# A change to a kernel

A Trainium2 kernel in raw Bass. Each change is traced through the code before it is run; then its result is given, and at the end why.

## The inputs

From the reference program:

~~~python
D_MODEL = 1024
BATCH = 1
SEQ = 512
DEPTH = 2
DEC_BATCH = 8
DEC_SEQ = 4
PAST_LEN = 1024
PAGE_SIZE = 128
N_BRANCH = 4
D_BR = D_MODEL // N_BRANCH
HEAD_DIM = 64
N_HEADS = D_BR // HEAD_DIM
CONV_W = 3
POOL_WINDOWS = (2, 4, 8, 16)
POOL_GROUP = D_BR // len(POOL_WINDOWS)
POOL_CTX = max(POOL_WINDOWS) - 1
RANK_W = D_MODEL // 16
RANK_A = D_MODEL // 16
RANK_G = D_MODEL // 8
D_CONV_IN = 3 * D_BR
D_RWKV_IN = 3 * D_BR + RANK_W + RANK_A + RANK_G
D_POOL_IN = D_BR
D_SB_IN = 3 * D_BR
D_IN = D_CONV_IN + D_RWKV_IN + D_POOL_IN + D_SB_IN
IN_SPLITS = (D_CONV_IN, D_CONV_IN + D_RWKV_IN, D_CONV_IN + D_RWKV_IN + D_POOL_IN)
RWKV_SPLITS = (D_BR, 2 * D_BR, 3 * D_BR, 3 * D_BR + RANK_W, 3 * D_BR + RANK_W + RANK_A)
D_FF = ((8 * D_MODEL // 3 + 127) // 128) * 128
N_MOD = 9
SB_BLOCK = 128
SB_BIAS_INIT = -8.0
EPS = 1e-6
LNX_EPS = 64e-5
kernel_name = 'hybrid_conv_rwkv7_pool_stickbreak_step'
~~~

The reference program's inputs, by name, type and shape:

~~~text
x_prompt: float32 [1, 512, 1024]
x_sample: float32 [8, 4, 1024]
c_prompt: float32 [1, 1024]
c_sample: float32 [8, 1024]
cache_k: float32 [2, 80, 128, 4, 64]
cache_v: float32 [2, 80, 128, 4, 64]
page_table: int32 [8, 8]
state_conv: float32 [2, 8, 2, 256]
state_shift: float32 [2, 8, 1024]
state_wkv: float32 [2, 8, 4, 64, 64]
state_pool: float32 [2, 8, 15, 256]
ada_w: float32 [2, 1024, 9216]
ada_b: float32 [2, 9216]
norm_g: float32 [2, 3, 1024]
w_ffn_up: float32 [2, 2, 1024, 5632]
w_ffn_down: float32 [2, 2, 2816, 1024]
w_in: float32 [2, 1024, 2816]
conv_w: float32 [2, 3, 256]
rwkv_mu: float32 [2, 1024]
rwkv_w0: float32 [2, 256]
rwkv_w2: float32 [2, 64, 256]
rwkv_a0: float32 [2, 256]
rwkv_a2: float32 [2, 64, 256]
rwkv_g2: float32 [2, 128, 256]
rwkv_k_k: float32 [2, 256]
rwkv_k_a: float32 [2, 256]
rwkv_r_k: float32 [2, 256]
rwkv_lnx_g: float32 [2, 256]
rwkv_lnx_b: float32 [2, 256]
pool_w: float32 [2, 4, 64, 64]
pool_scale: float32 [2, 256]
q_norm_g: float32 [2, 64]
k_norm_g: float32 [2, 64]
sb_bias: float32 [2, 4]
w_gate: float32 [2, 4, 1024, 1024]
w_branch: float32 [2, 4, 256, 1024]
w_out: float32 [2, 1024, 1024]
~~~

## The kernel

This version passes the check below. Parts that the changes do not touch are left out, as marked.

~~~python
from contextlib import ExitStack
import numpy as np
import concourse.bass as bass
from concourse import mybir
F32 = mybir.dt.float32
I32 = mybir.dt.int32
ALU = mybir.AluOpType
ACT = mybir.ActivationFunctionType
P = 128
D_MODEL, DEPTH = 1024, 2
KT = D_MODEL // P
TP, NSEQ, TD = 512, 8, 4
TS = NSEQ * TD
T = TP + TS
HALF = T // 2
NTT = TP // P
D_BR, HD, NH = 256, 64, 4
FF = 2816
FT = FF // P
DOWN_K = FT // 2
D_IN = 2816
NIN = D_IN // P
# ... lines 23 to 28 left out
PANEL = 2048
# ... lines 30 to 50 left out
    for at, m in ((IDENT, i == j), (ONES, i >= 0), (BLK, same(HD)), (TRI, i >= j), (CAUS, i < j)):
        c[:, at:at + P] = m
    for at, m in ((M16U, same(16) & (i < j)), (M16L, same(16) & (i > j)),
                  (E32L, same(32) & ~same(16) & (i > j)), (E64L, same(64) & ~same(32) & (i > j)),
                  (SU64, i < j), (LE64, i <= j), (ID64, i == j)):
# ... lines 56 to 75 left out
ADAB, NG, MU, CW, W0, A0, KK_, KA, RK, LG, LB, PSC, QN, KN, SBB = (
# ... lines 77 to 84 left out
NLP = SBR + 1
# ... lines 86 to 96 left out
CHUNK = 4
assert ADA_FIRST + ADA_UP == 9 * CHUNK
PAIRS = 10
# ... lines 100 to 112 stand in the diff
PAIR_ACT = {n: i + 1 for i, n in enumerate(("first_a", "first_b", "gate1_a", "gate1_b", "gate2_a", "gate2_b"))}
PAIR_DVE = {n: i + 1 for i, n in enumerate(
# ... lines 115 to 128 left out
DOWN_CHUNKS = ((0, 4), (4, 4), (8, 3))
DOWN = 4 * len(DOWN_CHUNKS)
SEVEN = ("down0", "out", "down1")
SEVEN_CHUNKS = (DOWN_CHUNKS, ((0, 4),), DOWN_CHUNKS)
STAGES = [([] if l else [("ada", ADA_FIRST, ADA_FIRST)]) +
          [("up0", FT, FT), ("down0", DOWN, DOWN), ("in", 11, 44),
           ("gate", 24, 2 * FILLS), ("gate_b", 8, 8), ("out", 4, 4),
# ... lines 136 to 140 left out
LOAD0, PART0 = [{} for _ in range(DEPTH)], [{} for _ in range(DEPTH)]
LOADS = PARTS = 0
for _l in range(DEPTH):
# ... lines 144 to 150 left out
def unit_of(stage, i):
    return UNIT0[stage] + i
# ... lines 153 to 155 left out
def last_part(l, stage, n):
# ... lines 157 to 160 left out
    elif stage == "gate":
        k = n // 2 * 8 + 7 + n % 2
# ... lines 163 to 169 stand in the diff
    def upto(self, layer, n):
        return layer * (self.per_layer * self.unit) + (n * self.unit + self.credit)
def build(nc, xT, cT, cst_d, lp_d, pages_d, w_ada, w_up, w_down, w_in, w_gate, w_branch, w_out,
          cache_d, o_y, o_k, o_v, o_conv, o_shift, o_wkv, o_pool):
    ctx = ExitStack()
    with ctx:
        def sb(name, shape, dt=F32):
            return ctx.enter_context(nc.sbuf_tensor(name, shape, dt))
        def signal(name, per_layer, credit=0, unit=1):
            return Signal(ctx.enter_context(nc.semaphore(name)), per_layer, credit, unit)
        x = sb("x", [P, KT, T])
        u = sb("u", [P, KT, T])
        proj = sb("proj", [P, NIN, T])
        y = sb("y", [P, KT, T])
        ring = sb("ring", [P, R, PANEL])
        masked_room = sb("masked_room", [P, 16 * P])
        cst = sb("cst", [P, NCST])
        lp = sb("lp", [P, NLP])
        mod = sb("mod", [P, 72, 9])
        mod_a = sb("mod_a", [P, 24, 9])
        csil = sb("csil", [P, KT, 32])
# ... lines 191 to 210 left out
        cache, at = carve(0, 4, 4, 256)
# ... lines 212 to 244 left out
        at = CR
        Bt, at = carve(at, 2, P)
        ARt, _ = carve(at, 2, 2, P)
        At, at = carve(at, 2, P)
        Rt, at = carve(at, 2, P)
        Kt_, at = carve(at, 2, P)
        Bp, at = carve(at, 2, P)
        Kp, at = carve(at, 2, P)
        mat0 = at
        MA, at = carve(at, 4, CH)
        MB, at = carve(at, 4, CH)
        MC, at = carve(at, 4, CH)
        MD, at = carve(at, 4, CH)
        ME, at = carve(at, 4, CH)
        MF, at = carve(at, 4, CH)
        ET32, at = carve(at, 4, CH)
# ... lines 261 to 266 left out
        e1, at = carve(0, 2, T)
        e3, at = carve(at, 2, T)
        e2, at = carve(at, 2, T)
        sig_d, at = carve(at, 2, HALF)
        prod_d, at = carve(at, HALF)
# ... lines 272 to 291 left out
        hid_sums = (ws[:, 0:15 * HALF].rearrange("p (s n) -> p s n", n=HALF),
                    u[:, :, :].rearrange("p a (b n) -> p (a b) n", n=HALF),
# ... lines 294 to 299 stand in the diff
        in7, in4 = wsum1[:, 0:2], wsum1[:, 2:4]
        in7, in4 = (v.rearrange("p (s a) (b k) m -> p s a b k m", s=2, b=2) for v in (in7, in4))
# ... lines 302 to 307 left out
        ps = ctx.enter_context(nc.psum_tensor("ps", [P, 8, 512], F32))
        def inner_room(v, i):
            return v[:, i // 2, 0, i % 2]
        def inner_tok(t, i):
# ... lines 312 to 314 left out
            v = proj[:, 20 + n // 2, HALF * (n % 2):HALF * (n % 2) + HALF] if n < 4 else \
# ... lines 316 to 354 left out
        def settled(bank=None):
            if bank is None:
                nc.vector.memset(pause_col(), 0.0)
            else:
                nc.tensor.matmul(ps[:, bank, 0:1], cst[:, ONES:ONES + P], cst[:, 0:1], start=True, stop=True)
        def col(at, n=1):
            return lp[:, at:at + n]
# ... lines 362 to 373 left out
        x_half_loaded = [signal(f"x_half_{i}_loaded", 0, unit=16) for i in range(2)]
# ... lines 375 to 377 left out
        kv_stored = signal("kv_stored", 2, unit=16)
        wkv_stored = signal("wkv_stored", 3, credit=16, unit=16)
        y_stored = signal("y_stored", 0, unit=16)
# ... lines 381 to 386 stand in the diff
        pr_pool = signal("pair_weight_sums", 2 * POOL_PAIRS)
        in_sums = signal("inner_token_sums", 2 * 12)
        mod_done = signal("mod_chunks", 9)
        mod_act = signal("mod_copies", 9)
# ... lines 391 to 403 left out
        wi_pe = signal("block_products", UNITS * 7)
        dn_act = signal("seven_scalar", 3 * 4)
        dn_dve = signal("seven_vector", 3 * 4 * 7)
# ... lines 407 to 416 left out
        merge_done = signal("merged", 8)
# ... lines 418 to 465 left out
        def _(sp_):
            sp_.dma_start(csil[:, :, :], cT).then_inc(cond_loaded.sem, 16)
            for i in range(2):
                sp_.dma_start(x[:, 4 * i:4 * i + 4, :], xT[:, 4 * i:4 * i + 4, :]).then_inc(x_half_loaded[i].sem, 16)
            def source(stage, l, i, s):
                if stage == "ada":
                    return w_ada[l * 36 + i]
                if stage in ("up0", "up1"):
                    f = int(stage[-1])
                    return w_up[l * (2 * FT) + f * FT + i]
                if stage.startswith("down"):
                    at = l * (2 * DOWN) + (i + (DOWN if stage == "down1" else 0))
# ... lines 478 to 480 left out
                if stage.startswith("gate"):
                    first = 12 if stage == "gate_b" else 0
                    return (w_branch if i % 2 else w_gate)[l * 16 + (first + i // 2)]
                return w_out[l * 4 + i]
            def cache_loads(l, turn):
                for n in (4 * turn + 2, 4 * turn + 3):
                    numbers = [page_number(sp_, n, pg) for pg in range(4)]
                    sp_.wait_ge(cache_used.sem, cache_used.upto(l, n - 3))
                    for pg in range(4):
                        sp_.dma_start(cache[:, n % 4, pg, :], page(l, n, numbers[pg]))\
                            .then_inc(cache_loaded[n % 4].sem, 16)
            def side_load(l, f, r, k):
# ... lines 493 to 499 stand in the diff
                sp_.wait_ge(wkv_stored.sem, wkv_stored.upto(l, 0))
                for stage, n, _ in STAGES[l]:
                    for i in range(n):
                        number = load_number(l, stage, i)
                        s = number % R
                        width = (1536 if stage.startswith("down") and i % 3 == 2 else
                                 512 if stage.startswith("gate") and i % 2 else PANEL)
# ... lines 507 to 514 stand in the diff
                                sp_.dma_start(cst[:, MASKS:NCST], cst_d[:, MASKS:NCST]).then_inc(mask_loaded.sem, 16)
                            sp_.dma_start(lp[:, NVEC:NLP], lp_d[l][:, NVEC:NLP]).then_inc(lp_rest_loaded.sem, 16)
                        if stage == "in" and i == 4:
                            if l == 0:
                                sp_.wait_ge(pages_loaded.sem, 16)
                            sp_.wait_ge(x_done.sem, x_done.upto(l, 8))
                        for turn in TURNS_AT.get((stage, i), ()):
                            cache_loads(l, turn)
                        if number >= R:
# ... lines 524 to 529 stand in the diff
                                for k in range(1, CHUNK):
                                    side_load(l, f, r, k)
                            if r + 1 <= PAIRS:
                                side_load(l, f, r + 1, 0)
            for p in range(3):
                sp_.wait_ge(x_done.sem, x_done.upto(DEPTH - 1, 16 + 2 * p + 2))
                sp_.dma_start(o_y[:, 2 * p:2 * p + 2, :], x[:, 2 * p:2 * p + 2, :]).then_inc(y_stored.sem, 16)
            for done, tile in ((23, 7), (24, 6)):
                sp_.wait_ge(x_done.sem, x_done.upto(DEPTH - 1, done))
                sp_.dma_start(o_y[:, tile, :], x[:, tile, :]).then_inc(y_stored.sem, 16)
            sp_.wait_ge(y_stored.sem, 5 * 16)
            sp_.wait_ge(stored.sem, stored.upto(DEPTH, 0))
            sp_.wait_ge(kv_stored.sem, kv_stored.upto(DEPTH, 0))
            sp_.wait_ge(wkv_stored.sem, wkv_stored.upto(DEPTH, 0))
        @block.gpsimd
        def _(pool):
            pool.dma_start(pages[:, :], pages_d).then_inc(pages_loaded.sem, 16)
            pool.wait_ge(pages_loaded.sem, 16)
            for l in range(DEPTH):
# ... lines 549 to 556 left out
                def block_sums(stage, place, unit, n):
# ... lines 558 to 564 left out
                    elif l or unit >= 2:
                        pool.wait_ge(wi_pe.sem, wi_pe.upto(l, 7 * (unit - 2) + 7))
# ... lines 567 to 579 left out
                def inner_sums(f, r, name, to, top, low):
                    nc.gpsimd.tensor_tensor(to[0], low[:, 0:2], low[:, 2:4], ALU.add).then_inc(pr_pool.sem, 1)
                    nc.gpsimd.tensor_tensor(to[2], top[:, 0:2], low[:, 0:2], ALU.subtract).then_inc(pr_pool.sem, 1)
                    pair_sums(pool, l, f, r, name + "s1")
                    nc.gpsimd.tensor_tensor(to[1], to[0], top[:, 0:2], ALU.subtract).then_inc(pr_pool.sem, 1)
                    pair_sums(pool, l, f, r, name + "s2")
                    nc.gpsimd.tensor_tensor(to[3], top[:, 2:4], to[1], ALU.subtract).then_inc(pr_pool.sem, 1)
                def inner_token_sums(f, t, in_place):
# ... lines 588 to 598 left out
                    else:
                        used = up_product(1, ("M6", "M7", "M4")[t - 1])
                        pool.wait_ge(t_sums.sem, t_sums.upto(l, 4 * f + 4))
                        pool.wait_ge(wi_pe.sem, wi_pe.upto(l, 7 * unit_of(f"up{f}", 0) + used))
                        nc.gpsimd.tensor_tensor(rooms[2], block(2, 1), block(0, 1), ALU.subtract).then_inc(in_sums.sem, 1)
                def pair_block_sums(f, r):
                    blocks = pair_blocks(f, r)
                    if r == 1:
                        pool.wait_ge(wi_pe.sem, wi_pe.upto(l, 7 * unit_of(f"up{f}", 0) + up_product(0, "M3")))
# ... lines 608 to 621 left out
                    if r == 1:
                        pool.wait_ge(wi_pe.sem, wi_pe.upto(l, 7 * unit_of(f"up{f}", 0) + up_product(1, "M3")))
# ... lines 624 to 668 left out
        def _(pe_):
            def mm(out, lhsT, rhs, start=True, stop=True, skip=False):
                return nc.tensor.matmul(out, lhsT, rhs, start=start, stop=stop, skip_group_check=skip)
            def cmat(at, n=P, rows=P):
                return cst[0:rows, at:at + n]
            def tile(b, w, c0, rhs, k0=0, nk=KT, ks=256, first=True, last=True):
                for k in range(nk):
                    for hf in range(2):
                        m = mm(ps[:, 2 * b + hf, 0:HALF], w[:, k * ks + c0:k * ks + c0 + P],
# ... lines 678 to 680 left out
            def keep_clock(n, bank):
                for _ in range(n):
                    mm(ps[:, bank, 0:MASKS], cmat(ONES), cst[:, 0:MASKS])
            def panel(l, stage, i):
                return panel_wait(pe_, l, stage, i)
            def sum_squares(l, n):
# ... lines 687 to 690 left out
                for step, k in enumerate((0, 6, 7)):
# ... lines 692 to 695 left out
                    for hf in range(2):
                        m = mm(ps[:, SUM_BANK[n] + hf, 0:HALF], cmat(ONES), squares(k)[:, hf * HALF:hf * HALF + HALF],
                               start=step == 0, stop=step == 2)
# ... lines 699 to 711 stand in the diff
            def side_modulation(l, f, r, k):
                chunk = chunk_of(l, f, r)
# ... lines 714 to 719 stand in the diff
                for c in range(2):
                    m = nc.tensor.transpose(ps[:, 7, c * P:c * P + P], turned_mod[:, c * P:c * P + P],
                                            cmat(IDENT))
                m.then_inc(mod_pe.sem, 1)
# ... lines 724 to 733 stand in the diff
                            pe_.wait_ge(const_loaded.sem, 16)
                            sum_squares(l, 0)
                        modulation(l, ring[:, panel(l, "ada", n), :], n, part)
                        if n % CHUNK == CHUNK - 1:
                            turn_modulation(l, n // CHUNK)
                    keep_clock(4, 5)
                def pair(r):
                    rooms = [load_number(l, f"up{f}", 2 * r + a) % R for a in range(2)]
                    def plain(bank, w, v, first, done):
                        for k in range(4):
                            m = mm(ps[:, bank, 0:HALF], w(k), v(k), start=first and k == 0, stop=k == 3, skip=True)
                        m.then_inc(done.sem, 1)
# ... lines 746 to 749 left out
                    def inner(bank, at, w, v, first=True):
                        for k in range(2):
                            m = mm(ps[:, bank, QUARTER * at:QUARTER * at + QUARTER], w(k), v(k),
# ... lines 753 to 778 left out
                    before = chunk_of(l, f, r - 1)
# ... lines 780 to 828 left out
                def product(bank, w, v, first, frees=False, u0=None):
# ... lines 830 to 835 left out
                    m.then_inc(wi_pe.sem, 1)
                for q in range(SINGLE):
# ... lines 838 to 849 left out
                    if q == 0:
                        panel(l, f"up{f}", q)
                        product(bx, w(0, 0), tok(0, 0), True, u0=0)
                        if l == f == 0:
                            keep_clock(3, 5)
# ... lines 855 to 862 left out
                        pe_.wait_ge(wi_act.sem, wi_act.upto(l, 3 * unit + 1))
                        product(bx, w(4, 0), tok(4, 0), False)
# ... lines 865 to 871 stand in the diff
                    product(by, w(4, P), ts_(3), False)
                    pe_.wait_ge(wi_dve.sem, wi_dve.upto(l, 6 * unit + 3))
# ... lines 874 to 877 left out
            def seven(l, d):
                f, chunks, half_rows = d // 2, SEVEN_CHUNKS[d], (DOWN_K, 4, DOWN_K)[d]
                def free_bank(p, j):
                    before = 7 * p + j - 8
                    if before >= 0:
                        p0, j0 = divmod(before, 7)
                        if j0 == 0:
                            pe_.wait_ge(dn_act.sem, dn_act.upto(l, 4 * d + p0 + 1))
                        else:
                            drained = (0, 1, 2, 3, 4, 6, 7)[j0]
                            pe_.wait_ge(dn_dve.sem, dn_dve.upto(l, 28 * d + 7 * p0 + drained))
                    elif d == 1:
                        if j == 0:
                            pe_.wait_ge(gb_dve.sem, gb_dve.upto(l, 20))
# ... lines 892 to 900 stand in the diff
                        pair_dve(pe_, l, f, PAIRS, "4.7")
                    else:
                        pair_dve(pe_, l, f, PAIRS, "c12_a" if j == 3 else "c12_b")
                for p in range(4):
                    for c, (k0, n) in enumerate(chunks):
                        place = len(chunks) * p + c
                        unit = unit_of(SEVEN[d], place)
# ... lines 908 to 912 left out
                        def tok(half, n0):
                            return lambda k: proj[:, half * half_rows + k0 + k, n0:n0 + HALF]
# ... lines 915 to 918 left out
                        def product(j, w, v, frees=False):
# ... lines 920 to 926 left out
                            m.then_inc(wi_pe.sem, 1)
                        panel(l, SEVEN[d], place)
                        if d == 1:
                            pe_.wait_ge(merge_done.sem, merge_done.upto(l, 4))
# ... lines 931 to 947 left out
            def last_gates(l, fill):
                def product(bank, w, v, first, frees=False):
# ... lines 950 to 953 left out
                    m.then_inc(wi_pe.sem, 1)
                for p in range(4):
# ... lines 956 to 991 left out
                    if p:
                        pe_.wait_ge(merge_done.sem, merge_done.upto(l, 2 * p))
                    else:
                        pe_.wait_ge(fill_sum.sem, fill_sum.upto(l, FILLS))
                    sb = panel(l, "gate_b", 2 * p + 1)
# ... lines 997 to 999 left out
            for l in range(DEPTH):
                if l == 0:
# ... lines 1002 to 1008 stand in the diff
                        if n % 4 == 0:
                            panel(l, "in", j)
                        if n >= 2:
                            pe_.wait_ge(in_done.sem, in_done.upto(l, n - 1))
                        if n == 2:
                            wait_u(l, 1, 16)
                            pe_.wait_ge(us_done.sem, us_done.upto(l, 2))
                        for k in range(KT):
                            if n == 0:
                                wait_u(l, 1, k + 1)
                            m = mm(ps[:, 4 + n % 2, 0:HALF], ring[:, load_number(l, "in", j) % R,
# ... lines 1020 to 1028 stand in the diff
                halves_in(12, 13)
                pe_.wait_ge(qk_ms.sem, qk_ms.upto(l, 1))
                tile(0, cmat(BLK), 0, sqk, 3, 1).then_inc(qk_sum.sem, 1)
                pe_.wait_ge(in_done.sem, in_done.upto(l, 12))
                for tt in range(4):
                    for ft in range(2):
                        nc.tensor.transpose(ps[:, 2 + tt // 2, (tt % 2) * 256 + ft * P:(tt % 2) * 256 + ft * P + P],
                                            proj[:, P_V + ft, tt * P:tt * P + P], cmat(IDENT))
                for ft in range(2):
                    m = nc.tensor.transpose(ps[0:TS, 6, ft * P:ft * P + P], proj[:, P_V + ft, TP:T],
                                            cmat(IDENT))
                m.then_inc(vt_pe.sem, 1)
                halves_in(13, 15)
# ... lines 1042 to 1398 left out
        def _(act):
# ... lines 1400 to 1403 left out
                act.wait_ge(act_own.sem, act_own.upto(layer, own[0]))
            def f(out, in_, func, **kw):
# ... lines 1406 to 1415 stand in the diff
                    act.wait_ge(sum_done.sem, sum_done.upto(l, n))
                if k >= 3:
                    act.wait_ge(sq_sum.sem, sq_sum.upto(l, 5 * n + k - 2))
                f(squares(k), x[:, tile, :], ACT.Square).then_inc(sq_done.sem, 1)
            def seven(l, d):
                chunks = len(SEVEN_CHUNKS[d])
                if d < 2 or l + 1 < DEPTH:
                    log_and_exp_tables()
                for p in range(4):
                    act.wait_ge(wi_pe.sem, wi_pe.upto(l, 7 * unit_of(SEVEN[d], chunks * p + chunks - 1) + 1))
                    if p:
                        act.wait_ge(dn_dve.sem, dn_dve.upto(l, 28 * d + 7 * (p - 1) + 2))
# ... lines 1428 to 1431 left out
                    f(first_out, ps[:, seven_bank(d, p, 0), 0:HALF], ACT.Copy).then_inc(dn_act.sem, 1)
                    if d < 2 or l + 1 < DEPTH:
                        square(l + d // 2, (d + 1) % 3, 2 * p, 2 * p + 1)
                        square(l + d // 2, (d + 1) % 3, 2 * p + 1, 2 * p)
            def norm(l, n):
# ... lines 1437 to 1452 left out
                for i, (a, b) in enumerate(((0, HALF), (HALF, TP)) if n == 1 else ((0, TP),)):
                    for k in range(KT):
                        act.wait_ge(un_done.sem, un_done.upto(l, U0[n] + 8 * i + k + 1))
                        f(u[:, k, a:b], u[:, k, a:b], ACT.Identity, scale=mod_a[:, 8 * n + k, 0:1],
                          bias=mod[:, 24 * n + k, 0:1]).then_inc(up_done.sem, 1)
            def ffn(l, n):
                norm(l, 2 * n)
                def pair(r):
                    before = chunk_of(l, n, r - 1)
                    if before is not None:
                        copy_modulation(l + n, before, side_done, side_number(l, n, r - 1, CHUNK - 1))
                    for a in range(2):
# ... lines 1465 to 1467 left out
                        f(pair_first[:, HALF * a:HALF * a + HALF], ps[:, 3 * a, 0:HALF], ACT.Copy).then_inc(pr_act.sem, 1)
# ... lines 1469 to 1476 left out
                for q in range(SINGLE):
                    unit, bx = n * SINGLE + q, 3 * (q % 2)
                    act.wait_ge(wi_pe.sem, wi_pe.upto(l, 7 * unit_of(f"up{n}", 0) + up_product(q, "M1")))
# ... lines 1480 to 1485 stand in the diff
                    act.wait_ge(wi_dve.sem, wi_dve.upto(l, 6 * unit + 5))
                    f(gate2, c12, ACT.Silu).then_inc(wi_act.sem, 1)
# ... lines 1488 to 1491 left out
            f(csil[:, :, :], csil[:, :, :], ACT.Silu).then_inc(csil_done.sem, 1)
            for l in range(DEPTH):
# ... lines 1494 to 1499 stand in the diff
                        .then_inc(qk_sq.sem, 1)
                def log_of_sum(i, b):
                    scale, at = (1.0, BIAS + 1) if i < 2 else (1.0 / HD, BIAS)
                    return f(halves(sqk[:, i, :]), pair(b), ACT.Ln, scale=scale, bias=cst[:, at:at + 1])
# ... lines 1504 to 1512 left out
                f(vtok[:, 0:4, :], ps[:, 2:4, :], ACT.Copy)
                f(vtok[0:TS, 4, :], ps[0:TS, 6, 0:256], ACT.Copy).then_inc(vt_act.sem, 1)
                act.wait_ge(kn_ready.sem, kn_ready.upto(l, 1))
                act.dma_start(o_k[l], proj[:, P_K:P_K + 2, :]).then_inc(kv_stored.sem, 16)
                act.dma_start(o_v[l], proj[:, P_V:P_V + 2, :]).then_inc(kv_stored.sem, 16)
                def log1p_exp(a, b, ready):
                    link(l, f(b, a, ACT.Abs))
                    link(l, f(b, b, ACT.Exp, scale=-1.0))
                    return f(b, b, ACT.Ln, bias=1.0)
# ... lines 1522 to 1527 left out
                for h in range(NH):
# ... lines 1529 to 1537 left out
                    f(y[po:po + HD, 6 + h // 2, 0:TP], ps[po:po + HD, 3, :], ACT.Copy).then_inc(at_act.sem, 1)
                    if h == 2:
# ... lines 1540 to 1545 left out
                        f(bn[:, :], bn[:, :], ACT.Ln, bias=1.0).then_inc(se_act.sem, 1)
# ... lines 1547 to 1551 left out
                f(bk[:, 0:512], ps[:, 6, :], ACT.Copy).then_inc(se_act.sem, 1)
# ... lines 1553 to 1569 left out
                f(halves(e1[:, 0, :]), pair(3), ACT.Sigmoid, bias=col(W0)).then_inc(rp_act.sem, 1)
                gates(2, 3)
                act.wait_ge(rp_pe.sem, rp_pe.upto(l, 2))
                f(halves(e1[:, 1, :]), pair(3), ACT.Sigmoid, bias=col(W0 + 1)).then_inc(rp_act.sem, 1)
# ... lines 1574 to 1586 left out
                for tt in range(NTT):
# ... lines 1588 to 1595 left out
                    f(vt, ps[:, 6, 0:256], ACT.Copy).then_inc(rw_act.sem, 1)
                    act.wait_ge(rw_pe.sem, tile_pe(3))
                    f(flat(MD), ps[:, 1, 0:256], ACT.Copy).then_inc(rw_act.sem, 1)
# ... lines 1599 to 1601 left out
                    f(flat(MB), ps[:, 7, 0:256], ACT.Copy).then_inc(rw_act.sem, 1)
                    act.wait_ge(rw_pe.sem, tile_pe(5))
                    f(flat(MC), ps[:, 1, 0:256], ACT.Copy).then_inc(rw_act.sem, 1)
                    gate(1)
                    for q in range(2):
                        act.wait_ge(rw_pe.sem, tile_pe(7 + 2 * q))
                        f(flat(MA), ps[:, 0, 0:256], ACT.Copy)
                        f(flat(MB), ps[:, 1, 0:256], ACT.Copy).then_inc(rw_act.sem, 1)
                        gate(2 + q)
                    for c in range(2):
                        rows = slice(CH * c, CH * c + CH)
                        act.wait_ge(rw_pe.sem, tile_pe(11 + 3 * c))
                        f(r0[rows, :], ps[rows, 0, 0:256], ACT.Copy).then_inc(rw_act.sem, 1)
# ... lines 1615 to 1618 left out
                f(vt[0:TS, :], ps[0:TS, 3, 0:256], ACT.Copy).then_inc(rs_act.sem, 1)
                gates(40, 41)
                act.wait_ge(rs_pe.sem, rs_pe.upto(l, 3))
                f(r0[0:TS, :], ps[0:TS, 2, 0:256], ACT.Copy).then_inc(rs_act.sem, 1)
                gates(41, 42)
                act.wait_ge(rs_pe.sem, rs_pe.upto(l, 4))
                f(sat[0:TS, :], ps[0:TS, 1, 0:256], ACT.Copy).then_inc(rs_act.sem, 1)
# ... lines 1626 to 1641 left out
                for p in range(4):
                    unit = unit_of("gate_b", p)
                    act.wait_ge(wi_pe.sem, wi_pe.upto(l, 7 * unit + 1))
# ... lines 1645 to 1648 left out
                    f(first_out, ps[:, 0, 0:HALF], ACT.Copy).then_inc(gb_act.sem, 1)
                    act.wait_ge(wi_pe.sem, wi_pe.upto(l, 7 * unit + 3))
                    if p:
                        act.wait_ge(merge_done.sem, merge_done.upto(l, 2 * p))
                    f(gt[:, 0, 0:HALF], ps[:, 0, 0:HALF], ACT.Sigmoid).then_inc(gb_act.sem, 1)
                    for k, to, got in ((3, gt[:, 1, HALF:T], third_out), (4, gt[:, 1, 0:HALF], fourth_out),
                                       (5, gt[:, 0, HALF:T], second_out)):
                        act.wait_ge(gb_dve.sem, gb_dve.upto(l, 5 * p + k))
                        f(to, got, ACT.Sigmoid).then_inc(gb_act.sem, 1)
# ... lines 1658 to 1661 left out
        def _(dve):
# ... lines 1663 to 1680 left out
            def norm(l, n):
# ... lines 1682 to 1697 left out
                tt_(us, us, by_seq(mod[:, 24 * n:24 * n + 8, 1:9]), ADD).then_inc(us_done.sem, 1)
            def first_hidden_sums(l, n, a, b):
                if a == 0:
                    dve.wait_ge(h_done.sem, h_done.upto(l, n * FT + DOWN_K + 4))
                for j in range(a, b):
                    i, k = j // 4, j % 4
                    to, low = hid_sum(0, i, k), DOWN_K + k
# ... lines 1705 to 1731 left out
            def seven(l, d):
# ... lines 1733 to 1741 left out
                for p in range(4):
                    unit, m0, m1 = unit_of(SEVEN[d], chunks * p + chunks - 1), 2 * p, 2 * p + 1
                    def products(k):
                        dve.wait_ge(wi_pe.sem, wi_pe.upto(l, 7 * unit + k))
                    def bank(j):
                        return ps[:, seven_bank(d, p, j), 0:HALF]
                    def drained(k):
                        dve.wait_ge(dn_dve.sem, dn_dve.upto(l, 28 * d + 7 * p + k))
# ... lines 1750 to 1754 left out
                    tt_(second_out, first_out, bank(1), ADD).then_inc(dn_dve.sem, 1)
                    products(3)
                    tt_(third_out, first_out, bank(2), ADD).then_inc(dn_dve.sem, 1)
# ... lines 1758 to 1761 left out
                    tt_(fourth_out, third_out, bank(3), ADD).then_inc(dn_dve.sem, 1)
                    products(5)
                    drained(3)
                    tt_(second_out, fourth_out, bank(4), ADD).then_inc(dn_dve.sem, 1)
# ... lines 1766 to 1768 left out
                    tt_(third_out, third_out, bank(5), ADD).then_inc(dn_dve.sem, 1)
                    tt_(fourth_out, fourth_out, bank(5), ADD).then_inc(dn_dve.sem, 1)
# ... lines 1771 to 1774 left out
                    tt_(third_out, third_out, bank(6), ADD).then_inc(dn_dve.sem, 1)
                    drained(7)
                    add_prompt(m0, 1, third_out)
                    add_sample(m0, third_out)
# ... lines 1779 to 1786 stand in the diff
                for n in norms:
                    m = stt(mod_a[:, 8 * n:8 * n + 8, :], mod[:, 24 * n + 8:24 * n + 16, :], 1.0,
                            over(lp[:, NG + 8 * n:NG + 8 * n + 8], 9), ADD, MUL)
                for g in gates:
                    m = ts(mod[:, g:g + 8, :], mod[:, g:g + 8, :], 0.5, MUL)
                if norms == (0,):
                    m.then_inc(mod_ready.sem, 1)
                    dve.wait_ge(mod_ready.sem, mod_ready.upto(l, 1))
                else:
                    link(l, m)
            def ffn(l, n):
# ... lines 1798 to 1806 left out
                def pair(r):
# ... lines 1808 to 1811 left out
                    def step(name, frm, to):
                        pair_pe(dve, l, n, r, name + ".1")
                        tt_(to[:, 0:QUARTER], frm[:, 0:QUARTER], got(1, 0, 1), ADD).then_inc(pr_dve.sem, 1)
                        pair_dve(dve, l, n, r, name + ".1")
                        tt_(to[:, 0:QUARTER], to[:, 0:QUARTER], got(1, 1, 2), ADD).then_inc(pr_dve.sem, 1)
                        pair_pe(dve, l, n, r, name + ".2")
                        tt_(blocks(to, 2, 4), blocks(frm, 2, 4), across(got(4, 0, 1), 2), ADD).then_inc(pr_dve.sem, 1)
# ... lines 1819 to 1821 left out
                        tt_(to[:, 3 * QUARTER:T], to[:, 3 * QUARTER:T], got(4, 1, 2), ADD).then_inc(pr_dve.sem, 1)
                        pair_pe(dve, l, n, r, name + ".3")
                        pair_dve(dve, l, n, r, name + ".5")
                        tt_(blocks(to, 1, 4), blocks(to, 1, 4), across(got(1, 0, 1), 3), ADD).then_inc(pr_dve.sem, 1)
# ... lines 1826 to 1835 left out
                    before = chunk_of(l, n, r - 1)
# ... lines 1837 to 1861 left out
                for q in range(SINGLE):
                    unit, by, bz = n * SINGLE + q, 3 * (q % 2) + 1, 3 * (q % 2) + 2
                    def products(k):
                        dve.wait_ge(wi_pe.sem, wi_pe.upto(l, 7 * unit_of(f"up{n}", 0) + up_product(q, k)))
# ... lines 1866 to 1884 left out
                    own_done(4)
                    scalar(2)
# ... lines 1887 to 1892 stand in the diff
                    hidden_sums(l, n, 1, i)
                if n == 0:
                    modulation_factors(l, 7, (1,), (16,))
# ... lines 1896 to 1898 left out
            def pooling(l):
                z = proj[:, P_POOL:P_POOL + 2, :]
# ... lines 1901 to 1903 left out
                V.tensor_copy(pes[:, :, :, 0:CTX], lp[:, SPOOL:SPOOL + 2 * NSEQ * CTX].rearrange(
# ... lines 1905 to 1989 left out
            def evict(l, a, b):
                for n in range(a, b):
                    j, c, hf = in_half(n)
                    dve.wait_ge(part.sem, part.upto(0, PART0[l]["in"] + n + 1))
                    V.tensor_copy(proj[:, 2 * IN_ORDER[j] + c, hf * HALF:hf * HALF + HALF], ps[:, 4 + n % 2, 0:HALF])\
                        .then_inc(in_done.sem, 1)
            def attention(l):
# ... lines 1997 to 2066 left out
                dve.wait_ge(kv_stored.sem, kv_stored.upto(l, 2))
# ... lines 2068 to 2269 left out
            def gate_sums(l, i):
                def to(i, n=4):
                    return hid_sums[0][:, 4 * i:4 * i + n, :]
                b11, b12, b21, b22 = u[:, 0:4, 0:HALF], u[:, 0:4, HALF:T], u[:, 4:8, 0:HALF], u[:, 4:8, HALF:T]
                if i == 0:
                    tt_(to(0), b12, b11, SUB).then_inc(g_sums.sem, 1)
                elif i == 1:
                    dve.wait_ge(g_sums.sem, g_sums.upto(l, 1))
                    tt_(to(1), b22, to(0), SUB).then_inc(g_sums.sem, 1)
                elif i == 2:
                    tt_(to(2), b22, b12, SUB).then_inc(g_sums.sem, 1)
                else:
                    dve.wait_ge(fill_sum.sem, fill_sum.upto(l, FILLS))
                    dve.wait_ge(g_sums.sem, g_sums.upto(l, 2))
                    tt_(to(3, 3), b21[:, 0:3], to(1, 3), SUB).then_inc(g_sums.sem, 1)
                    tt_(gate_sum(3, 3), b21[:, 3], gate_sum(1, 3), SUB).then_inc(g_sums.sem, 1)
            def last_gates(l):
# ... lines 2287 to 2290 left out
                for p in range(4):
                    unit = unit_of("gate_b", p)
                    def products(k):
                        dve.wait_ge(wi_pe.sem, wi_pe.upto(l, 7 * unit + k))
# ... lines 2295 to 2311 left out
                    for q in range(2):
                        m = merged[:, 2 * p + q, :]
                        if q:
                            dve.wait_ge(part.sem, part.upto(0, PART0[l]["gate_b"] + 2 * p + 2))
# ... lines 2316 to 2319 left out
                        tt_(m, m, gt[:, q, :], ADD).then_inc(merge_done.sem, 1)
                    if p == 1:
                        dve.wait_ge(merge_done.sem, merge_done.upto(l, 4))
                        tt_(out_sums(0), m12, m11, SUB).then_inc(o_sums.sem, 1)
                dve.wait_ge(merge_done.sem, merge_done.upto(l, 8))
# ... lines 2325 to 2354 left out
            for l in range(DEPTH):
                own[0] = 0
                dve.wait_ge(lp_loaded.sem, lp_loaded.upto(l, 1))
                ffn(l, 0)
                if l == 0:
# ... lines 2360 to 2367 stand in the diff
                qk_norm(l)
                evict(l, 13, 15)
# ... lines 2370 to 2377 left out
                assert own[0] == VEC_LINKS, ("VEC_LINKS", own[0])
def kernel(**a):
# ... lines 2380 to 2382 left out
    L = DEPTH
# ... lines 2384 to 2413 left out
    down = np.zeros((L, 2, 4, len(DOWN_CHUNKS), P, PANEL), np.float32)
# ... lines 2415 to 2444 left out
    kp, ks = both(r["o_k"], (1, TP, D_BR), (NSEQ, TD, D_BR))
# ... lines 2446 to 2453 left out
~~~

## The check

Each version is built for the chip and then run in the instruction-level simulator with its race detector on. The run must end, and the outputs must be finite and agree with the reference within bounds. A version can fail by a data race, a semaphore race, a deadlock, NaN or inf, wrong values, a read of memory that it has not written, or a refusal by the build. The simulator fills memory that was never written with NaN and refuses most reads of bytes that still belong to an earlier tile. The race detector takes semaphore waits and drains, with what follows from them, as order. Queue order serves between TensorE's matmuls and transposes, except in the row-tile case below; on another engine it does not order a compute instruction's write after an earlier compute instruction's read, whatever the distance. It also counts as data races, when nothing orders them, two engines on one PSUM bank and 32-partition quadrant, reads included; two matmuls from different row tiles of one tiling mode into one bank and quadrant; and two Pool instructions in which different Q7 cores both read or both write the same 16 partitions, the cores being counted from each operand's start partition. A wait on an engine's compute instruction covers its earlier compute instructions. Most reads of SBUF or PSUM bytes last written under another tensor's name are refused, padding included.

## Change 1, to the kernel above

~~~diff
--- before.py
+++ after.py
@@ -100,13 +100,19 @@
 SINGLE = FT - 2 * PAIRS
 QUARTER = HALF // 2
 HID_ROOM = (8, 9, 10, 11, 12, 13, 14, 4, 5, 6, 7, 0, 1, 2, 3)
+MOD_ORDER = (0, 1, 2, 3, 4, 6, 7, 5, 8)
 def chunk_of(l, f, r):
     if f == 0:
-        return r + 1 if 1 <= r <= 7 else None
+        return r + 1 + l if 1 <= r <= 5 - l else None
     return r - 2 if l + 1 < DEPTH and r in (2, 3) else None
 def side_number(l, f, r, k):
     before = [(a, b, c) for a in range(DEPTH) for b in range(2) for c in range(1, PAIRS + 1)
               if (a, b, c) < (l, f, r) and chunk_of(a, b, c) is not None]
+    return CHUNK * len(before) + k + 1
+def norm_chunk(l, n):
+    return (2 if l else None, 7, 8)[n]
+def norm_number(l, n, k):
+    before = [1 for a in range(DEPTH) for b in range(3) if (a, b) < (l, n) and norm_chunk(a, b) is not None]
     return CHUNK * len(before) + k + 1
 PAIR_PE = {n: i + 1 for i, n in enumerate(
     ("M1a", "M1b", "6.1", "6.2", "M2a", "6.3", "M2b", "7.1", "7.2", "M5a", "7.3", "M5b", "4.1", "4.2", "4.3"))}
@@ -163,7 +169,7 @@
     else:
         k = n + 1
     return PART0[l][stage] + k
-VEC_LINKS, ACT_LINKS, RW_LINKS = 145, 15, 5
+VEC_LINKS, ACT_LINKS, RW_LINKS = 146, 15, 5
 class Signal:
     def __init__(self, sem, per_layer, credit=0, unit=1):
         self.sem, self.per_layer, self.credit, self.unit = sem, per_layer, credit, unit
@@ -294,6 +300,11 @@
                     y[:, :, :].rearrange("p a (b n) -> p (a b) n", n=HALF))
         turned_mod = ptmp[:, 256:512]
         side = ws[:, 2048:2048 + PANEL]
+        def mod_room(n, k):
+            if n == 2 and k == 3:
+                return side
+            a = (8, 12, 16)[k] if n == 2 else (0, 11, 4, 15)[k]
+            return proj[:, a:a + 4, :].rearrange("p a n -> p (a n)")[:, 0:PANEL]
         pair_s1 = ws[:, 0:2048].rearrange("p (b a k m) -> p b a k m", b=2, a=2, k=4)
         pair_s2 = masked_room[:, 0:1024].rearrange("p (a k m) -> p a k m", a=2, k=4)
         in6 = masked_room[:, 1024:2048].rearrange("p (s k m) -> p s k m", s=4, k=2)
@@ -381,6 +392,8 @@
         part = signal("part_done", 0, credit=1)
         side_loaded = signal("side_panel_loaded", 0, unit=16)
         side_done = signal("side_panel_used", 0)
+        norm_loaded = signal("norm_panel_loaded", 0, unit=16)
+        norm_used = signal("norm_panel_used", 0)
         pr_pe = signal("pair_products", 2 * PAIRS * len(PAIR_PE))
         pr_act = signal("pair_scalar", 2 * PAIRS * len(PAIR_ACT))
         pr_dve = signal("pair_vector", 2 * PAIRS * len(PAIR_DVE))
@@ -493,7 +506,24 @@
                 chunk = chunk_of(l, f, r)
                 if chunk is not None:
                     sp_.wait_ge(side_done.sem, side_number(l, f, r, k) - 1) if side_number(l, f, r, k) > 1 else None
-                    sp_.dma_start(side, w_ada[(l + f) * 36 + chunk * CHUNK + k]).then_inc(side_loaded.sem, 16)
+                    if f and (r, k) == (2, 0):
+                        sp_.wait_ge(norm_used.sem, norm_used.upto(0, norm_number(l, 2, CHUNK - 1)))
+                    sp_.dma_start(side, w_ada[(l + f) * 36 + MOD_ORDER[chunk] * CHUNK + k]).then_inc(side_loaded.sem, 16)
+            def norm_load(l, n, k):
+                sp_.dma_start(mod_room(n, k), w_ada[l * 36 + MOD_ORDER[norm_chunk(l, n)] * CHUNK + k])\
+                    .then_inc(norm_loaded.sem, 16)
+            def norm_loads(l, stage, i):
+                if stage == "out" and i == 3:
+                    sp_.wait_ge(wi_pe.sem, wi_pe.upto(l, 7 * unit_of("gate_b", 3) + 7))
+                    sp_.wait_ge(merge_done.sem, merge_done.upto(l, 8))
+                    sp_.wait_ge(kv_stored.sem, kv_stored.upto(l, 2))
+                    for k in range(CHUNK):
+                        norm_load(l, 2, k)
+                if i < 2 and (stage == "in" or stage == "up0" and l):
+                    before, down = (l, "down0") if stage == "in" else (l - 1, "down1")
+                    sp_.wait_ge(wi_pe.sem, wi_pe.upto(before, 7 * unit_of(down, 9 + i) + 7))
+                    for k in range(2 * i, 2 * i + 2):
+                        norm_load(l, 1 if stage == "in" else 0, k)
             used = {}
             for l in range(DEPTH):
                 sp_.wait_ge(mix_done.sem, mix_done.upto(l, 0))
@@ -507,8 +537,9 @@
                         if stage == "ada" and i == 2:
                             sp_.dma_start(cst[:, 0:MASKS], cst_d[:, 0:MASKS]).then_inc(const_loaded.sem, 16)
                             sp_.dma_start(lp[:, 0:NVEC], lp_d[l][:, 0:NVEC]).then_inc(lp_loaded.sem, 16)
-                        if stage == "up1" and i == 3 and l + 1 < DEPTH:
+                        if stage == "up1" and i == 5 and l + 1 < DEPTH:
                             sp_.wait_ge(mix_done.sem, mix_done.upto(l, 1))
+                            sp_.wait_ge(mod_done.sem, mod_done.upto(l, 9))
                             sp_.dma_start(lp[:, 0:NVEC], lp_d[l + 1][:, 0:NVEC]).then_inc(lp_loaded.sem, 16)
                         if stage == "up0" and i == 12:
                             if l == 0:
@@ -524,6 +555,7 @@
                             sp_.wait_ge(part.sem, part.upto(0, used[s]))
                         sp_.dma_start(ring[:, s, 0:width], source(stage, l, i, s)).then_inc(loaded[s].sem, 16)
                         used[s] = last_part(l, stage, i)
+                        norm_loads(l, stage, i)
                         if stage in ("up0", "up1") and i % 2 and i >= 3:
                             f, r = int(stage[-1]), (i - 3) // 2
                             if 1 <= r <= PAIRS:
@@ -699,13 +731,13 @@
                 m.then_inc(sum_done.sem, 1)
             def wait_u(l, n, k):
                 pe_.wait_ge(up_done.sem, up_done.upto(l, U0[n] + k))
-            def modulation(l, w, n, done):
+            def modulation(l, w, n, done, bank=6):
                 chunk, kp = n // CHUNK, n % CHUNK
                 if kp == 0:
                     pe_.wait_ge(mod_act.sem, mod_act.upto(l, chunk))
                 for kk in range(2):
                     for j in range(4):
-                        m = mm(ps[32 * j:32 * j + 32, 6, 0:256], csil[:, 2 * kp + kk, :],
+                        m = mm(ps[32 * j:32 * j + 32, bank, 0:256], csil[:, 2 * kp + kk, :],
                                w[:, kk * 1024 + j * 256:kk * 1024 + j * 256 + 256],
                                start=kp == 0 and kk == 0, stop=kp == 3 and kk == 1, skip=True)
                 m.then_inc(done.sem, 1)
@@ -714,6 +746,12 @@
                 if chunk is not None:
                     pe_.wait_ge(side_loaded.sem, side_loaded.upto(0, side_number(l, f, r, k)))
                     modulation(l + f, side, chunk * CHUNK + k, side_done)
+            def norm_modulation(l, n):
+                d = (2, 0, 1)[n]
+                pe_.wait_ge(dn_dve.sem, dn_dve.upto(l if n else l - 1, 28 * d + 21 + (2, 2, 3)[n]))
+                for k in range(CHUNK):
+                    pe_.wait_ge(norm_loaded.sem, norm_loaded.upto(0, norm_number(l, n, k)))
+                    modulation(l, mod_room(n, k), norm_chunk(l, n) * CHUNK + k, norm_used, 2 if n == 2 else 6)
             def turn_modulation(l, chunk):
                 pe_.wait_ge(mod_act.sem, mod_act.upto(l, chunk + 1))
                 pe_.wait_ge(mod_done.sem, mod_done.upto(l, chunk))
@@ -724,10 +762,10 @@
             def ffn(l, f):
                 if f:
                     sum_squares(l, 2)
-                    keep_clock(4, 5)
+                    norm_modulation(l, 2)
                 elif l:
                     sum_squares(l, 0)
-                    keep_clock(4, 5)
+                    norm_modulation(l, 0)
                 else:
                     for n in range(ADA_FIRST):
                         if n == 2:
@@ -865,7 +903,11 @@
                     pe_.wait_ge(t_sums.sem, t_sums.upto(l, 4 * f + 3))
                     pe_.wait_ge(wi_dve.sem, wi_dve.upto(l, 6 * unit + 1))
                     product(by, ws_(2), ts_(2), False)
+                    if q == 0 and f:
+                        pe_.wait_ge(mod_act.sem, mod_act.upto(l, 9))
                     product(bz, ws_(0), ts_(0), True)
+                    if q == 0 and norm_chunk(l, 2 * f) is not None:
+                        turn_modulation(l, norm_chunk(l, 2 * f))
                     pe_.wait_ge(wi_dve.sem, wi_dve.upto(l, 6 * unit + 2))
                     pe_.wait_ge(w_sums.sem, w_sums.upto(l, sums_at + 4))
                     pe_.wait_ge(t_sums.sem, t_sums.upto(l, 4 * f + 4))
@@ -892,9 +934,9 @@
                         if j == 1:
                             pe_.wait_ge(merge_done.sem, merge_done.upto(l, 8))
                     elif p == 1:
-                        pe_.wait_ge(mod_act.sem, mod_act.upto(l, 9 + 2 * f * (l + 1 < DEPTH)))
+                        pe_.wait_ge(mod_act.sem, mod_act.upto(l, 9 + 2 * (l + 1 < DEPTH) if f else 7))
                     elif j == 0:
-                        pe_.wait_ge(mod_done.sem, mod_done.upto(l, 9 + 2 * f * (l + 1 < DEPTH)))
+                        pe_.wait_ge(mod_done.sem, mod_done.upto(l, 9 + 2 * (l + 1 < DEPTH) if f else 7))
                     elif j in (1, 4):
                         pair_act(pe_, l, f, PAIRS, "gate1_a" if j == 1 else "gate1_b")
                     elif j in (2, 5):
@@ -1002,7 +1044,7 @@
                     pe_.wait_ge(x_done.sem, x_done.upto(l, 0))
                 ffn(l, 0)
                 sum_squares(l, 1)
-                keep_clock(3, 5)
+                norm_modulation(l, 1)
                 def halves_in(a, b):
                     for n in range(a, b):
                         j, c, hf = in_half(n)
@@ -1020,9 +1062,11 @@
                                                                        k * 256 + c * P:k * 256 + c * P + P],
                                    u[:, k, hf * HALF:hf * HALF + HALF], start=k == 0, stop=k == KT - 1)
                         m.then_inc(part.sem, 1)
-                halves_in(0, 12)
+                halves_in(0, 8)
+                turn_modulation(l, norm_chunk(l, 1))
+                halves_in(8, 12)
                 pe_.wait_ge(qk_sq.sem, qk_sq.upto(l, 2))
-                pe_.wait_ge(mod_done.sem, mod_done.upto(l, 9))
+                pe_.wait_ge(mod_done.sem, mod_done.upto(l, 8))
                 for i in range(3):
                     m = tile((0, 1, 3)[i], cmat(BLK), 0, sqk, i, 1)
                 m.then_inc(qk_sum.sem, 1)
@@ -1406,10 +1450,10 @@
                 return nc.scalar.activation(out, in_, func, **kw)
             def log_and_exp_tables():
                 nc.scalar.preload_act_table_set("natural_log_exp_and_others")
-            def copy_modulation(l, chunk, done, number):
+            def copy_modulation(l, chunk, done, number, bank=6):
                 act.wait_ge(done.sem, done.upto(0, number))
                 act.wait_ge(mod_pe.sem, mod_pe.upto(l, chunk))
-                f(turned_mod, ps[:, 6, 0:256], ACT.Copy).then_inc(mod_act.sem, 1)
+                f(turned_mod, ps[:, bank, 0:256], ACT.Copy).then_inc(mod_act.sem, 1)
             def square(l, n, k, tile):
                 act.wait_ge(x_done.sem, x_done.upto(l, 8 * n - 7 + k if n or l else 0))
                 if k == 0 and (l or n):
@@ -1480,6 +1524,8 @@
                     if q:
                         act.wait_ge(wi_dve.sem, wi_dve.upto(l, 6 * (unit - 1) + 4))
                     f(first_out, ps[:, bx, 0:HALF], ACT.Copy).then_inc(wi_act.sem, 1)
+                    if q == 0 and norm_chunk(l, 2 * n) is not None:
+                        copy_modulation(l, norm_chunk(l, 2 * n), norm_used, norm_number(l, 2 * n, CHUNK - 1), 2 if n else 6)
                     act.wait_ge(wi_pe.sem, wi_pe.upto(l, 7 * unit_of(f"up{n}", 0) + up_product(q, "M2")))
                     act.wait_ge(h_done.sem, h_done.upto(l, n * FT + q))
                     f(gate1, ps[:, bx, 0:HALF], ACT.Silu).then_inc(wi_act.sem, 1)
@@ -1494,6 +1540,7 @@
                 own[0] = 0
                 ffn(l, 0)
                 norm(l, 1)
+                copy_modulation(l, norm_chunk(l, 1), norm_used, norm_number(l, 1, CHUNK - 1))
                 for i in range(2):
                     act.wait_ge(in_done.sem, in_done.upto(l, 4 * i + 4))
                     f(sqk[:, 2 * i:2 * i + 2, :], proj[:, P_Q + 2 * i:P_Q + 2 * i + 2, :], ACT.Square)\
@@ -1779,8 +1826,9 @@
             def keep_modulation(l, chunk):
                 dve.wait_ge(mod_pe.sem, mod_pe.upto(l, chunk + 1))
                 got = ps[:, 7, 0:256].rearrange("p (c j n) -> p c j n", c=2, j=4)[:, :, :, 0:9]
-                to = mod[:, 8 * chunk:8 * chunk + 8, :].rearrange("p (j c) n -> p c j n", c=2)
-                bias = lp[:, ADAB + 8 * chunk:ADAB + 8 * chunk + 8].rearrange("p (j c) -> p c j", c=2)
+                at = 8 * MOD_ORDER[chunk]
+                to = mod[:, at:at + 8, :].rearrange("p (j c) n -> p c j n", c=2)
+                bias = lp[:, ADAB + at:ADAB + at + 8].rearrange("p (j c) -> p c j", c=2)
                 tt_(to, got, bias.unsqueeze(3).to_broadcast([P, 2, 4, 9]), ADD).then_inc(mod_done.sem, 1)
             def modulation_factors(l, chunks, norms, gates):
                 dve.wait_ge(mod_done.sem, mod_done.upto(l, chunks))
@@ -1887,6 +1935,10 @@
                     tt_(hid[:, q, 0:HALF], gate1, c21, MUL).then_inc(wi_dve.sem, 1)
                     scalar(3)
                     tt_(hid[:, q, HALF:T], gate2, third_out, MUL).then_inc(h_done.sem, 1)
+                    if q == 0 and norm_chunk(l, 2 * n) is not None:
+                        keep_modulation(l, norm_chunk(l, 2 * n))
+                        if n:
+                            modulation_factors(l, 9, (), (64,))
                 for r in range(1, PAIRS + 1):
                     pair(r)
                 for i in range(4):
@@ -2360,8 +2412,10 @@
                     dve.wait_ge(mask_loaded.sem, 16)
                 dve.wait_ge(lp_rest_loaded.sem, lp_rest_loaded.upto(l, 1))
                 norm(l, 1)
-                evict(l, 0, 12)
-                modulation_factors(l, 9, (2,), (64,))
+                evict(l, 0, 8)
+                keep_modulation(l, norm_chunk(l, 1))
+                evict(l, 8, 12)
+                modulation_factors(l, 8, (2,), ())
                 dve.wait_ge(stored.sem, stored.upto(l, 0))
                 V.memset(qs[:, :, :], 0.0)
                 evict(l, 12, 13)
~~~

### Trace

1. The hunks, in order.
- Constants: `MOD_ORDER`, a new `chunk_of`, `norm_chunk`, `norm_number`. VEC_LINKS goes from 145 to 146.
- `mod_room(n, k)`: panels of 2048 floats in `proj` tiles, or `side` for n=2, k=3.
- Semaphores `norm_loaded` (unit 16) and `norm_used`.
- SP: `side_load` gains a wait; `norm_load` and `norm_loads` are new; the `lp` load for the next layer moves from up1 i==3 to i==5 and waits for `mod_done` 9.
- PE: `modulation` takes a bank; `norm_modulation` replaces three `keep_clock` calls; `turn_modulation` is called at q==0 of the singles and after `halves_in(0, 8)`; the `mod_act` and `mod_done` waits in `seven` change.
- ACT: `copy_modulation` takes a bank; two new calls.
- DVE: `keep_modulation` goes through `MOD_ORDER`; new calls; `modulation_factors` counts change.

2. Chunk accounting, layer 0. ADA_FIRST + ADA_UP = 36 and nine chunks exist. The old f=0 map gave r 1..7 to chunks 2..8, so ADA_FIRST covers chunks 0 and 1. New, l=0: r 1..5 give 2..6, in1 gives 7, up1 single gives 8. All nine are covered.
Layer 1: old f=1 of layer 0 gives r=2,3 to chunks 0,1 of layer 1. New: `norm_chunk(1,0)=2`, then r 1..4 give r+2 = 3..6, then 7, then 8. This closes too.

3. Does `MOD_ORDER` deliver each factor before its use? Positions 0..6 hold mod chunks 0,1,2,3,4,6,7; position 7 is chunk 5, position 8 is chunk 8. Norm 1 uses mod 24..39, chunks 3 and 4; `modulation_factors(l, 7, (1,), (16,))` also halves chunk 2; seven positions suffice. Norm 2 uses mod 48..63, chunks 6 and 7, held at positions 5 and 6, so count 8 suffices. Gate 40 is chunk 5 at position 7; the old call passed gates (64,) only, chunk 8, which moves to count 9 after up1's q==0. Gate 64 is first read by down1. The first ADA loads use `l * 36 + i` for chunks 0 and 1, where the order is the identity.

4. Link count. `modulation_factors` with norms != (0,) ends in `link(l, m)`, and a third such call per layer is added: (1,), (2,), and now ((), (64,)). With norms empty, `m` comes from the gate loop, so it is defined. One link more matches 146.

5. SP numbering. `side_number` for l=0: f=0 gives r 1..5 (20 panels), f=1 gives 8. The wait of number-1 in `side_load` holds each overwrite of one side panel by the next. Norm order: `norm_number(0,1,k)` = 1..4, (0,2) 5..8, (1,0) 9..12, (1,1) 13..16, (1,2) 17..20. Issue order: in of layer 0, out i==3, up0 of layer 1, in, out; this matches.

6. Is `norm_loaded` a semaphore that different increments can meet? Four loads for one chunk are in flight together: `for k in range(CHUNK): norm_load(l, 2, k)`, all `then_inc(norm_loaded.sem, 16)`. PE waits `norm_loaded.upto(0, norm_number(l, n, k))`, value 16·number, for k=0 first. With number 1, the wait is for 16, while load 2 may already have posted some of its engines' increments. The Trainium skill states this exactly: with two DMAs in flight on one semaphore, a wait for 16·(k+1) can pass before DMA k has fully landed, because DMA k+1's engine completions fill the count. It asks for one semaphore per in-flight slot.

7. Does anything order those loads? In `norm_load` there is no wait between the k loads: in "in" i=0, k=0 and k=1 are issued back to back after the single wait on `wi_pe`. In i=1, the wait is on the product of down0's panel 10, not on `norm_loaded`. For "out" i==3 four go at once. By contrast `side_load` keeps one panel in flight: it waits `side_done ... - 1` before each load, so `side_loaded` is ordered. The ring uses `loaded[s]` per slot, and `cache_loaded[n % 4]` per slot, with x halves on `x_half_loaded[i]`. The existing code therefore splits its semaphores wherever loads overlap.
Counterexamples in the base: `kv_stored` takes two stores, but its waiters use `upto(l, 2)`, the full total; `wkv_stored` and `stored` are likewise awaited at totals on the lines shown. `y_stored` is awaited at 5·16. A wait at the total is met only when all have landed. The per-k wait on `norm_loaded` is an intermediate value of several outstanding DMAs, which is a new thing.

8. Can queue order rescue it? Both loads go on SP's queue. The skill says completion is not FIFO per issuing engine: engines finish independently. So no line orders load k+1's increments after PE's wait for load k.

9. Rooms in time. n=1: `proj` tiles 0..3, 11..14, 4..7, 15..18. down0 reads `hid` through `proj[:, half * half_rows + k0 + k]`, DOWN_K=11: chunks (0,4) reads tiles 0..3 and 11..14, (4,4) tiles 4..7 and 15..18. place 9 is p=3's first chunk, 10 the second, so `wi_pe` for 9+i frees the pairs, and k=0,1 and k=2,3 match the freed tiles.
PE reads these rooms before `halves_in` and DVE's `evict` writes `proj` after `part`; PE's matmuls precede `part` increments in order, so that write is covered.

10. n=2 rooms: tiles 8..11, 12..15, 16..19 and `side`. Waits are on `gate_b`, `merge_done` 8 and `kv_stored` 2. `side` is in `ws` at 2048..4095; its last mixer users are in left-out lines. The side load of f=1 r=2 waits `norm_used` before overwriting. The hidden writes of up1 into proj 8.. come from DVE after products that follow `norm_modulation` on PE.

11. PSUM. n=1 and n=0 write bank 6; n=2 writes bank 2. `norm_modulation` waits `dn_dve` at 21 + 2 or 3 of the last `p`; the `seven_bank` mapping is left out, so bank ownership cannot be fully confirmed. `turn_modulation` at q==0 writes bank 7; bx, by and bz at q==0 are banks 0..2. The added `mod_act` 9 wait before `product(bz...)` frees bank 2 after ACT's copy.

12. Deadlock check at q==0: PE's `product(bz)` waits for ACT's copy, which follows `first_out` and waits `norm_used`, already issued. `mod_pe` for chunk 8 is counted after 8 turns. The `lp` wait at up1 i==5 needs `mod_done` 9, given after q==0's DVE work on panel 0; this is no cycle on the lines shown.

13. Weighing. Rooms, counts and order hold where visible. The fault that stands is step 6: intermediate waits on a semaphore shared by up to four outstanding DMAs. It is met at layer 0's first norm load, on every schedule, before any later doubtful bank. The forecast is a semaphore race on `norm_panel_loaded`; the stale panel data would follow from it.

Verdict before the run: it fails with a semaphore race (chance of passing: 10 in 100).

### Result

The version failed with a semaphore race.

~~~text
SemaphoreRace: PE (I-8683) waits for semaphore $123 norm_panel_loaded >= 16, which can be met by SP (I-183) (incremented it to 16) and also by SP (I-189) (incremented it to 64): on hardware the wait may pass after either.
~~~

## Trying a fix

Step 6 found this. PE's wait for `norm_panel_loaded >= 16` is for k=0, while SP's I-189, unordered with it, takes the shared count to 64. Each k needs its own semaphore; a wait for 64 would do too, but would give up panel-by-panel starts.

~~~diff
--- before.py
+++ after.py
@@ -393,5 +393,5 @@
         side_loaded = signal("side_panel_loaded", 0, unit=16)
         side_done = signal("side_panel_used", 0)
-        norm_loaded = signal("norm_panel_loaded", 0, unit=16)
+        norm_loaded = [signal(f"norm_panel_{k}_loaded", 0, unit=16) for k in range(CHUNK)]
         norm_used = signal("norm_panel_used", 0)
         pr_pe = signal("pair_products", 2 * PAIRS * len(PAIR_PE))
@@ -512,5 +512,5 @@
             def norm_load(l, n, k):
                 sp_.dma_start(mod_room(n, k), w_ada[l * 36 + MOD_ORDER[norm_chunk(l, n)] * CHUNK + k])\
-                    .then_inc(norm_loaded.sem, 16)
+                    .then_inc(norm_loaded[k].sem, 16)
             def norm_loads(l, stage, i):
                 if stage == "out" and i == 3:
@@ -751,5 +751,5 @@
                 pe_.wait_ge(dn_dve.sem, dn_dve.upto(l if n else l - 1, 28 * d + 21 + (2, 2, 3)[n]))
                 for k in range(CHUNK):
-                    pe_.wait_ge(norm_loaded.sem, norm_loaded.upto(0, norm_number(l, n, k)))
+                    pe_.wait_ge(norm_loaded[k].sem, norm_loaded[k].upto(0, norm_number(l, n, CHUNK - 1) // CHUNK))
                     modulation(l, mod_room(n, k), norm_chunk(l, n) * CHUNK + k, norm_used, 2 if n == 2 else 6)
             def turn_modulation(l, chunk):
~~~

Each semaphore now takes one load per norm chunk, and PE waits for 16, 32, 48, 64 and 80 in turn. The next load into the same slot is issued only after SP waits for `wi_pe` products that PE issues after the previous norm wait, so its increment is ordered. Three more semaphores should fit. The remaining risk is a fault hidden so far: the use of bank 2, or of `side` and the `proj` rooms in left-out lines. The printed waits make a pass more likely than not. Chance of passing: 77 in 100.

The patched version passed the check.

The run confirms that per-`k` semaphores remove the race; the patched version was not run on a chip. It is a cure: PE waits before each panel as before, with no order added between loads. The cost is three semaphores. No other printed place shows the slip.

## Why change 1 failed

The message names the wait and the increments that can meet it, and the Trainium skill's DMA page gives the rule: of two DMAs in flight on one semaphore, the later one's engines can fill a count meant for the earlier. Before the change these chunks went through `side`, whose loads wait for `side_done`, so one was in flight at a time. A chip could multiply stale bytes of the room.

The trace in hindsight. The forecast was right, and step 6 decided it.

Step 7 is false where it says the code "splits its semaphores wherever loads overlap": `cache_loads` issues four page loads on one `cache_loaded[n % 4]`, with no wait between them. Whether their waiter asks for the total is in left-out lines.

The other counts recompute: 36 panels, numbers 1 to 20, `MOD_ORDER` positions and the room tiles.

Step 11 rested on the left-out `seven_bank`, and step 10 left the `ws` users open. The patched version passed with those lines unchanged, which settles both doubts for the simulator only.

To carry over. When a change issues several DMA loads without waiting between them, check whether they share a semaphore that a consumer awaits at an intermediate count; the total, or a semaphore per in-flight slot, shows that a given load has landed.
